# A change to a kernel

A Trainium2 kernel in Tile. Each change is traced through the code before it is run; then its result is given, and at the end why.

## The inputs

From the reference program:

~~~python
D_MODEL = 1024
BATCH = 1
SEQ = 256
DEPTH = 4
GRID_W = 64
CTX_LEN = 256
N_MIXERS = 3
ALPHA = (2 * DEPTH) ** 0.25
BETA = (8 * DEPTH) ** -0.25
LN_EPS = 1e-5
SCAN_BLOCK = 128
S5_GROUP = 16
S5_GROUPS = D_MODEL // S5_GROUP
S5_STATE = 64
ML_INNER = 2 * D_MODEL
ML_HEADS = 4
ML_HEAD_DIM = ML_INNER // ML_HEADS
ML_CONV = 3
CV_KERNEL = 31
FFN_HIDDEN = ((8 * D_MODEL // 3 + 255) // 256) * 256
FFN_CONV = 3
N_S5_LAYERS = (DEPTH + 2) // 3
N_ML_LAYERS = (DEPTH + 1) // 3
N_CV_LAYERS = DEPTH // 3
kernel_name = 'hybrid_s5_mlstm_conformer_prefix_trunk'
F32 = jnp.float32
~~~

The reference program's inputs, by name, type and shape:

~~~text
x: float32 [1, 256, 1024]
c: float32 [1, 1024]
ctx: float32 [1, 256, 1024]
c_ctx: float32 [1024]
mod_w: float32 [4, 1024, 6144]
mod_b: float32 [4, 6144]
post_ln_g: float32 [4, 2, 1024]
post_ln_b: float32 [4, 2, 1024]
ffn_w_gate: float32 [4, 1024, 2816]
ffn_w_up: float32 [4, 1024, 2816]
ffn_conv_w: float32 [4, 3, 3, 2816]
ffn_conv_b: float32 [4, 2816]
ffn_w_down: float32 [4, 2816, 1024]
s5_lambda_re: float32 [2, 2, 64, 64]
s5_lambda_im: float32 [2, 2, 64, 64]
s5_log_dt: float32 [2, 2, 64]
s5_b_re: float32 [2, 2, 64, 64, 16]
s5_b_im: float32 [2, 2, 64, 64, 16]
s5_c_re: float32 [2, 2, 64, 16, 64]
s5_c_im: float32 [2, 2, 64, 16, 64]
s5_d: float32 [2, 1024]
s5_w_glu: float32 [2, 1024, 2048]
s5_b_glu: float32 [2, 2048]
ml_w_up: float32 [1, 1024, 4096]
ml_conv_w: float32 [1, 3, 2048]
ml_conv_b: float32 [1, 2048]
ml_w_q: float32 [1, 2048, 2048]
ml_w_k: float32 [1, 2048, 2048]
ml_w_v: float32 [1, 2048, 2048]
ml_w_gates: float32 [1, 3, 2048, 16]
ml_b_gates: float32 [1, 16]
ml_gn_g: float32 [1, 2048]
ml_skip: float32 [1, 2048]
ml_w_down: float32 [1, 2048, 1024]
cv_w_in: float32 [1, 1024, 2048]
cv_b_in: float32 [1, 2048]
cv_dw_w: float32 [1, 31, 1024]
cv_dw_b: float32 [1, 1024]
cv_ln_g: float32 [1, 1024]
cv_ln_b: float32 [1, 1024]
cv_w_out: float32 [1, 1024, 1024]
cv_b_out: float32 [1, 1024]
~~~

## The kernel

This version passes the check below. Parts that the changes do not touch are left out, as marked.

~~~python
import math
from collections import deque
from contextlib import ExitStack
import numpy as np
import concourse.bass as bass
import concourse.tile as tile
from concourse import mybir
F32 = mybir.dt.float32
F32R = mybir.dt.float32r
AF = mybir.ActivationFunctionType
ALU = mybir.AluOpType
P = 128
D = 1024
DEPTH = 4
KD = D // P
FH = 2816
NF = FH // P
E = 2048
KE = E // P
NH = 4
HD = 512
G = 64
GS = 16
ALPHA = (2 * DEPTH) ** 0.25
EPS = 1e-5
NEG = -1e30
TWO_PI = 2.0 * math.pi
MAGIC = 12582912.0
# ... lines 29 to 31 left out
CTX, LAT = 0, 1
NB = 64 * 64
NH16 = 6
WHL = 5
W32 = 5
NF5 = 8
NKEEP = 3
PE_TAPS = (0, -2, 2, -4, 4, -6, 6)
POOL_TAPS = (-15, 15, -14, 14, -13, 13, -12, 12)
def rd(ap):
    return ap.bitcast(F32)
def view(ap, dims, off=0):
    return bass.AP(tensor=ap.tensor, offset=ap.offset + off, ap=[list(ap.ap[0])] + [list(d) for d in dims])
class Trunk:
    def __init__(self, ctx, tc, A, out):
        self.tc, self.nc, self.A, self.out = tc, tc.nc, A, out
        ep = lambda **k: ctx.enter_context(tc.tile_pool(**k))
        self.cp = ep(name="cp", bufs=1)
# ... lines 50 to 57 left out
        c = self.cp.tile([P, 560], F32, name="consts")
# ... lines 59 to 68 left out
        self.lncol = self.cp.tile([P, 2 * DEPTH, 2, KD], F32, name="lncol")
        nc.sync.dma_start(self.lncol, A["lncol"])
        self.mods = {}
        cc = self.cp.tile([P, KD, 2], F32, name="ccin")
        nc.sync.dma_start(cc, A["cc"])
        self.cs = self.cp.tile([P, KD, 32], F32, name="cs")
# ... lines 75 to 88 left out
    def fill(self, n=1):
        for _ in range(n):
            if self.fillers:
                self.fillers.popleft()()
    def drain(self):
        self.fill(len(self.fillers))
    def mm(self, name="mm"):
        return self.pm.tile([P, 512], F32, tag="mm", name=name)
    def acc(self, name="acc"):
        return self.pa.tile([P, 512], F32, tag="acc", name=name)
    def f5(self, name):
        return self.sp.tile([P, 512], F32, tag="f5", name=name, bufs=NF5)
    def slot(self, name, dt=F32):
        return self.hp.tile([P, 4096], dt, tag="h", name=name, bufs=NH16)
    def quarters(self, name, dt=F32R):
        st = {"n": 0}
        def get(_=None):
            i = st["n"] % 4
            if i == 0:
                st["t"] = self.slot(name, dt).rearrange("p (a n) -> p a n", a=4)
            st["n"] += 1
            q = st["t"][:, i]
            return q.rearrange("p (h n) -> p h n", h=2) if dt == F32R else q
        return get
    def zt(self, name):
        return self.zp.tile([P, D], F32, tag="z", name=name, bufs=4)
    def eng(self, n, rate_g=2.1, base_g=150.0, rate_v=1.04, base_v=70.0):
        v, g = self.load["V"] + n * rate_v + base_v, self.load["G"] + n * rate_g + base_g
        if v <= g:
            self.load["V"] = v
            return self.nc.vector
        self.load["G"] = g
        return self.nc.gpsimd
    def lo(self, out, src, hi, e=None):
        if e is None:
            e = self.lo_pat[self.lo_n % len(self.lo_pat)]
            self.lo_n += 1
        (self.nc.vector if e == "V" else self.nc.gpsimd).tensor_tensor(out=out, in0=src, in1=rd(hi), op=ALU.subtract)
    def split(self, src, hi, lo, e=None, he="A"):
        nc = self.nc
        if he == "A":
            nc.scalar.copy(hi, src)
        elif he == "V":
            nc.vector.tensor_copy(hi, src)
        else:
            nc.gpsimd.tensor_scalar(out=hi, in0=src, scalar1=1.0, scalar2=None, op0=ALU.mult)
        self.lo(lo, src, hi, e)
    def wraw(self, src, tag="w32", bufs=W32):
        w = self.wp.tile([P, 1024], F32, tag=tag, name=tag, bufs=bufs)
        dst = w if len(src.shape) == 2 else w.rearrange("p (k n) -> p k n", k=src.shape[1])
        self.last_w = self.nc.sync.dma_start(dst, src)
        return w
    def wload(self, src):
        w = self.wraw(src)
        hl = self.wp.tile([P, 2, 1024], F32R, tag="whl", name="whl", bufs=WHL)
        self.split(w, hl[:, 0], hl[:, 1])
        return hl
    def mm3(self, ps, wh, wl, xh, xl, first, last):
        mm = self.nc.tensor.matmul
        mm(ps, wh, xh, start=first, stop=False)
        mm(ps, wh, xl, start=False, stop=False)
        self.last_mm = mm(ps, wl, xh, start=False, stop=last)
    def dense(self, outs, X, spans):
        for a, b in spans:
            for ps, hls in outs:
                nk = len(X)
                kc = nk // len(hls)
                for k in range(nk):
                    w = hls[k // kc].rearrange("p h (k n) -> p h k n", k=kc)[:, :, k % kc]
                    x = X[k]
                    self.mm3(ps[:, a:b], w[:, 0], w[:, 1], x[:, 0, a:b], x[:, 1, a:b], k == 0, k == nk - 1)
# ... lines 160 to 178 left out
        def mms(t):
            ts = slice(t * P, (t + 1) * P)
            res = []
            for half in range(2):
                ps = self.acc(f"tl{t}")
                for k in range(nk):
                    w = hls[k][:, :, half * 512:(half + 1) * 512]
                    self.mm3(ps, X[k][:, 0, ts], X[k][:, 1, ts], w[:, 0], w[:, 1], k == 0, k == nk - 1)
                res.append(ps)
            return res
        return self.close(tts, mms, lambda t, r: [emit(t, half, r[half]) for half in range(2)], end)
    def close(self, tts, mms, emit, end, X=None):
        R, z, hdst, nxt = end
        if nxt and X is None:
            X = nxt["begin"]()
        pend, outs = None, []
# ... lines 195 to 216 left out
    def mod_units(self, l, order=(1, 0, 2, 4, 3, 5), ring=("w32", W32), late=False):
        nc, A = self.nc, self.A
        st = {}
        def begin():
            col = self.cp.tile([P, 6, KD, 2], F32, tag="mcol", name=f"mcol{l}", bufs=2)
            self.mods[l] = (col, self.dp.tile([4, D], F32, name=f"grow{l}"))
        def unit(v, k):
            if k == 0:
                mb = self.sp.tile([P, 256], F32, tag="mb", name="mb", bufs=1)
                nc.sync.dma_start(mb, A["modb"][l, v])
                st[v] = (mb, self.mm(f"mod{v}"))
            mb, ps = st[v]
            w = self.wraw(A["modw"][l, k * P:(k + 1) * P, v * D:(v + 1) * D], *ring)
            for q in range(4):
                nc.tensor.matmul(ps[32 * q:32 * q + 32, 0:256], self.cs[:, k, :], w[:, q * 256:(q + 1) * 256],
                                 start=(k == 0), stop=(k == KD - 1), skip_group_check=True)
        def finish(v):
            mb, ps = st.pop(v)
            col, grow = self.mods[l]
            r = self.sp.tile([P, 256], F32, tag="mrow", name=f"mrow{v}", bufs=1)
# ... lines 237 to 252 left out
    def ucols(self, l, sub, fold):
        nc = self.nc
        col, _ = self.mods[l]
# ... lines 256 to 258 left out
        ab = self.cp.tile([P, 2, KD, 2], F32, tag="ucol", name=f"ucol{l}{sub}", bufs=2)
# ... lines 260 to 265 left out
    def ut_pair(self, part, n, cols, X):
# ... lines 267 to 270 left out
        for k in range(KD):
# ... lines 272 to 274 left out
            u = self.sp.tile([P, 256], F32, tag="u2", name="u2", bufs=2)
# ... lines 276 to 284 left out
    def norm(self, dst, src, width, e="A"):
        nc = self.nc
        ns = (width + 511) // 512
        st = self.sp.tile([P, 2, 6], F32, tag="st", name="st", bufs=4)
        for i in range(ns):
            nc.vector.bn_stats(st[:, i, :], src[:, i * 512:(i + 1) * 512])
        mv = self.sp.tile([P, 4], F32, tag="mv", name="mv", bufs=4)
# ... lines 292 to 300 left out
    def rows(self, l, sub, tts):
        nc, A = self.nc, self.A
        blk = self.quarters("rows", F32)
        _, grow = self.mods[l]
        R = {}
# ... lines 306 to 317 left out
        hs = slice(half * 512, half * 512 + 512)
# ... lines 319 to 331 left out
    def post(self, R, z, t, dst):
        nc = self.nc
        if dst(t) is None:
            return
        e, q = (nc.vector, nc.sync) if self.final else (nc.gpsimd, nc.gpsimd)
        for half in range(2):
            hs = slice(half * 512, half * 512 + 512)
            hh = self.f5("hh")
            e.tensor_tensor(out=hh, in0=z[t][:, hs], in1=R["lng"][:, hs], op=ALU.mult)
            e.tensor_tensor(out=hh, in0=hh, in1=R["lnb"][:, hs], op=ALU.add)
            q.dma_start(dst(t)[:, hs], hh)
    def hdram(self, name):
        h = self.dp.tile([4, P, D], F32, name=name)
        return lambda t: h[t]
    def ffn(self, l, X, tts, hsrc, hdst, pool, nxt, mid=None):
# ... lines 347 to 351 left out
        cw = self.sp.tile([P, NF, 10], F32, tag="cw", name="cw", bufs=1)
# ... lines 353 to 371 left out
        def part(f0, f1, first, ts=tts, hook=None):
            def emit(t, half, ps):
                self.resid(R, z, hsrc, t, half, ps, first)
            self.natural([hid[f] for f in range(f0, f1)],
                         lambda half, k: A["fdn"][l, half, f0 + k:f0 + k + 2].rearrange("k p n -> p k n"), ts, emit, hook)
        def end(ts):
            part(12, 18, False, ts)
            return self.tail([hid[f] for f in range(18, 22)], lambda k: A["fdn"][l, :, 18 + k].rearrange("h p n -> p h n"), ts,
                             lambda t, half, ps: self.resid(R, z, hsrc, t, half, ps, False), (R, z, hdst, nxt))
        gu((0, 1), True)
        gu(range(2, 12))
        R = self.rows(l, 1, tts)
# ... lines 384 to 389 left out
        steps = deque(mid(z))
        def hook(n):
            for _ in range(min(n, len(steps))):
                steps.popleft()()
# ... lines 394 to 404 left out
        def tap(out, src, i):
            nc.vector.scalar_tensor_tensor(out=out, in0=src, scalar=w[:, i:i + 1], in1=out, op0=ALU.mult, op1=ALU.add)
# ... lines 407 to 423 left out
    def conformer(self, l, X, hsrc, hdst, pool, nxt):
        nc, A = self.nc, self.A
        V = nc.vector
        hact, dact, yact = self.quarters("hx"), self.quarters("dg"), self.quarters("cvy")
        cw = self.sp.tile([P, KD, 32], F32, tag="cw", name="cvw", bufs=1)
        nc.sync.dma_start(cw, A["cvdw"])
        cb = self.sp.tile([P, KD, 4], F32, tag="cb", name="cvb", bufs=1)
# ... lines 431 to 435 left out
        def span(o):
            return max(0, -o), 256 - max(0, o)
# ... lines 438 to 460 left out
            def prod(dst, o):
                a, b = span(o)
                nc.scalar.activation(s2(dst)[:, :, a:b], s2(hm)[:, :, a + o:b + o], AF.Copy, scale=cw[:, i, o + 15:o + 16])
# ... lines 464 to 499 left out
        Y = []
# ... lines 501 to 513 left out
    def finish(self, l, Y, src, tsrc, hsrc, hdst, nxt, bias=None):
        R = self.rows(l, 0, range(4))
        z = {t: self.zt(f"z{t}") for t in range(4)}
        self.natural(Y[:-4], src, range(4), lambda t, half, ps: self.resid(R, z, hsrc, t, half, ps, True, bias))
        X = self.tail(Y[-4:], tsrc, range(4), lambda t, half, ps: self.resid(R, z, hsrc, t, half, ps, False),
                      (R, z, hdst, nxt))
        return X, z
    def mlstm(self, l, X, hsrc, hdst, pool, nxt):
        nc, A = self.nc, self.A
        V = nc.vector
# ... lines 524 to 526 left out
        mc = self.sp.tile([P, KE, 6], F32, tag="cw", name="mlcol", bufs=1)
        nc.sync.dma_start(mc, A["mlcol"])
        bg = self.sp.tile([8, 2], F32, tag="bg", name="bg", bufs=1)
        nc.sync.dma_start(bg, A["mlbg"])
        dt = lambda n, *s: self.dp.tile([*s, P, 512], F32, name=n)
        xs, bs, vs, ss = dt("xs", KE), dt("bs", KE), dt("vs", NH, 4), dt("ss", NH, 4)
        us = self.dp.tile([KD, P, 2, 512], F32, name="us")
        for k in range(KD):
            nc.sync.dma_start(us[k], rd(X[k]))
        hc = self.sp.tile([P, KE, 2], F32, tag="hc", name="hc", bufs=1)
        V.tensor_scalar(out=hc, in0=mc[:, :, 4:6], scalar1=0.5, scalar2=None, op0=ALU.mult)
# ... lines 538 to 564 left out
        first = [True] * 4
        def gates(which, e, rhs_list, last):
            q = e % 4
            for j, r in enumerate(rhs_list):
                nc.tensor.matmul(gp[32 * q:32 * q + 16, :], wg[:, which, e, :], r, start=first[q],
                                 stop=last and j == len(rhs_list) - 1, skip_group_check=True)
                first[q] = False
# ... lines 572 to 647 left out
        def zunit(n=1):
            for _ in range(n):
                e = next(zn, None)
                if e is None:
                    return
                if not zst:
                    zst["t"] = self.slot("zz").rearrange("p (a n) -> p a n", a=8)
                pz = self.mm("pz")
                self.dense([(pz, [self.wload(A["mlup"][e, 1])])], X2, [(0, 512)])
                th = f5("th")
                nc.scalar.activation(th, pz, AF.Tanh, scale=0.5)
                V.scalar_tensor_tensor(out=zst["t"][:, e % 8], in0=th, scalar=1.0, in1=pz, op0=ALU.add, op1=ALU.mult)
        r8s = self.quarters("r8", F32)
        r8b = deque()
        def r8(name):
            if not r8b:
                q = r8s()
                r8b.extend([q[0:8, 0:512], q[0:8, 512:1024]])
            return r8b.popleft()
# ... lines 667 to 671 left out
        for fold, dst, j in ((self.foldi, gi, 0), (self.foldf, gf, 1)):
# ... lines 673 to 677 left out
        a8 = self.sp.tile([8, 512], F32, tag="a8", name="a8", bufs=1)
        V.tensor_scalar(out=t1, in0=gf, scalar1=-1.0, scalar2=None, op0=ALU.mult)
        V.tensor_tensor(out=t1, in0=t1, in1=gf, op=ALU.min)
        nc.scalar.activation(t2, t1, AF.Exp)
        nc.scalar.activation(t2, t2, AF.Ln, bias=1.0)
        V.tensor_scalar(out=t1, in0=gf, scalar1=0.0, scalar2=None, op0=ALU.min)
        V.tensor_tensor(out=lf, in0=t1, in1=t2, op=ALU.subtract)
        V.memset(t1, 1.0)
        def scan(out, d0, d1, init, op0, op1, bwd):
            if not bwd:
                V.tensor_tensor_scan(out=out, data0=d0, data1=d1, initial=init, op0=op0, op1=op1)
                return
            for a, b in ((0, 256), (256, 512)):
                ini = init if a == 0 else out[:, 0:1]
                rv = lambda x: view(x, [[-1, 256]], off=b - 1)
                V.tensor_tensor_scan(out=rv(out), data0=rv(d0), data1=rv(d1), initial=ini, op0=op0, op1=op1)
        Fb, gb = r8("Fb"), r8("gb")
        def both(dst, tmpb, d0, d1, init, op0, op1):
            scan(dst, d0, d1, init, op0, op1, False)
            scan(tmpb, d0, d1, init, op0, op1, True)
            V.tensor_scalar(out=dst, in0=dst, scalar1=self.dmask[:, 0:1], scalar2=None, op0=ALU.mult)
            V.scalar_tensor_tensor(out=dst, in0=tmpb, scalar=self.dmask[:, 1:2], in1=dst, op0=ALU.mult, op1=ALU.add)
        both(Fc, Fb, t1, lf, 0.0, ALU.mult, ALU.add)
        V.tensor_tensor(out=a8, in0=gi, in1=Fc, op=ALU.subtract)
        both(g8, gb, t1, a8, 0.0, ALU.mult, ALU.max)
        V.tensor_tensor(out=m8, in0=Fc, in1=g8, op=ALU.add)
        nc.scalar.activation(m8, m8, AF.Exp, scale=-1.0)
        V.tensor_scalar(out=g8, in0=g8, scalar1=-1.0, scalar2=None, op0=ALU.mult)
        gm = self.cp.tile([P, 4, 2, 8], F32, name="gm")
# ... lines 707 to 712 left out
        Y = []
        yact = self.quarters("Y")
        def stage_a(hd):
# ... lines 716 to 726 left out
            VV = []
            for s in range(4):
                v = f5("vr")
                nc.sync.dma_start(v, vs[hd, s])
                if s % 2 == 0:
                    v2 = self.wp.tile([P, 2, 1024], F32R, tag="whl", name="V", bufs=WHL)
# ... lines 733 to 736 left out
        def stage_w(hd, t, ab):
# ... lines 738 to 740 left out
            den = self.sp.tile([P, 8], F32, tag="den", name="den", bufs=3)
# ... lines 742 to 771 left out
            return pw
        def stage_t(t, pw, pt):
            for s in range(2 if t < 2 else 4):
                nc.tensor.transpose(pt[s][:, t * P:(t + 1) * P], pw[:, s * P:(s + 1) * P], self.ident)
        def stage_p(pt):
            PT = []
            pact = self.quarters("PT")
            for s in range(4):
                a = 0 if s < 2 else 256
                x = pact()
                self.split(pt[s][:, a:], x[:, 0, a:], x[:, 1, a:], e="V")
                PT.append(x)
            return PT
        def stage_v(t, PT, VV):
            nb = 2 if t < 2 else 4
            ts = slice(t * P, (t + 1) * P)
            ps = self.mm("pv")
            for s in range(nb):
                self.mm3(ps, PT[s][:, 0, ts], PT[s][:, 1, ts], VV[s][:, 0], VV[s][:, 1], s == 0, s == nb - 1)
            n = f5("hn")
            self.norm(n, ps, 512)
            return n
# ... lines 794 to 808 left out
        for hd in range(NH + 1):
# ... lines 810 to 822 left out
            if hd < NH:
                PT = stage_p(pt)
# ... lines 825 to 829 left out
    def s5_small(self, o, blk):
        nc, A = self.nc, self.A
        V = nc.vector
        S = [self.f5(f"s5s{i}").rearrange("p (a n) -> p a n", a=4) for i in range(3)]
        lre, dt, ang, mag = (S[0][:, i] for i in range(4))
        t1, t2, nr, rr = (S[1][:, i] for i in range(4))
        sn, cs_, lim, _ = (S[2][:, i] for i in range(4))
        crci = self.sp.tile([P, 2, 128], F32, tag="crci", name=f"crci{o}", bufs=1)
        cr, ci = crci[:, 0], crci[:, 1]
        for h in range(2):
            hs = slice(64 * h, 64 * h + 64)
            nc.sync.dma_start(lre[hs], A["s5lam"][o, 0])
            nc.sync.dma_start(lim[hs], A["s5lam"][o, 1])
        nc.sync.dma_start(dt, A["s5dt"][o:o + 1].broadcast_to([P, 128]))
        tt = lambda out, a, b, op: V.tensor_tensor(out=out, in0=a, in1=b, op=op)
        ts1 = lambda out, a, s, op: V.tensor_scalar(out=out, in0=a, scalar1=s, scalar2=None, op0=op)
        ts1(lre, lre, -1e-4, ALU.min)
        nc.scalar.activation(dt, dt, AF.Exp)
        tt(t1, lre, dt, ALU.mult)
        nc.scalar.activation(mag, t1, AF.Exp)
        tt(ang, lim, dt, ALU.mult)
        V.tensor_scalar(out=rr, in0=ang, scalar1=1.0 / TWO_PI, scalar2=MAGIC, op0=ALU.mult, op1=ALU.add)
        ts1(rr, rr, MAGIC, ALU.subtract)
        for cst in (C1, C2, C3):
            V.scalar_tensor_tensor(out=ang, in0=rr, scalar=-cst, in1=ang, op0=ALU.mult, op1=ALU.add)
        V.tensor_scalar(out=ang, in0=ang, scalar1=math.pi, scalar2=-math.pi, op0=ALU.min, op1=ALU.max)
        nc.scalar.activation(sn, ang, AF.Sin)
        nc.scalar.activation(cs_, ang, AF.Sin, scale=0.5)
        tt(cs_, cs_, cs_, ALU.mult)
        V.tensor_scalar(out=cs_, in0=cs_, scalar1=-2.0, scalar2=1.0, op0=ALU.mult, op1=ALU.add)
        PW = [blk(f"pw{d}").rearrange("p (k r g) -> p k r g", k=8, r=2) for d in range(2)]
        for d in range(2):
            ds = slice(64 * d, 64 * d + 64)
            tt(PW[d][:, 0, 0], mag[:, ds], cs_[:, ds], ALU.mult)
            tt(PW[d][:, 0, 1], mag[:, ds], sn[:, ds], ALU.mult)
            lbr, lbi = PW[d][:, 0, 0], PW[d][:, 0, 1]
            ts1(nr[:, ds], lbr, -1.0, ALU.add)
            tt(t1[:, ds], nr[:, ds], lre[:, ds], ALU.mult)
            tt(t2[:, ds], lbi, lim[:, ds], ALU.mult)
            tt(cr[:, ds], t1[:, ds], t2[:, ds], ALU.add)
            tt(t1[:, ds], lbi, lre[:, ds], ALU.mult)
            tt(t2[:, ds], nr[:, ds], lim[:, ds], ALU.mult)
            tt(ci[:, ds], t1[:, ds], t2[:, ds], ALU.subtract)
        tt(t1, lre, lre, ALU.mult)
        tt(t2, lim, lim, ALU.mult)
        tt(t1, t1, t2, ALU.add)
        V.reciprocal(mag, t1)
        tt(cr, cr, mag, ALU.mult)
        tt(ci, ci, mag, ALU.mult)
        w = self.f5("pww").rearrange("p (a n) -> p a n", a=2)
        for d in range(2):
            for base, n in ((1, 1), (2, 2), (4, 4)):
                x = PW[d][:, 0:n]
                br = PW[d][:, base - 1, 0].unsqueeze(1).to_broadcast([P, n, 64])
                bi = PW[d][:, base - 1, 1].unsqueeze(1).to_broadcast([P, n, 64])
                dst = PW[d][:, base:base + n]
                w1 = w[:, 0, 0:n * 64].rearrange("p (a n) -> p a n", a=n)
                w2 = w[:, 1, 0:n * 64].rearrange("p (a n) -> p a n", a=n)
                tt(w1, x[:, :, 0], br, ALU.mult)
                tt(w2, x[:, :, 1], bi, ALU.mult)
                tt(dst[:, :, 0], w1, w2, ALU.subtract)
                tt(w1, x[:, :, 0], bi, ALU.mult)
                tt(w2, x[:, :, 1], br, ALU.mult)
                tt(dst[:, :, 1], w1, w2, ALU.add)
        a8 = self.cp.tile([P, 2, 2, 2, 32], F32, tag="s5a8", name=f"s5a8_{o}", bufs=1)
        for g2 in range(2):
            hs = slice(64 * g2, 64 * g2 + 64)
            for d in range(2):
                p8 = PW[d][hs, 7]
                for ri in range(2):
                    V.tensor_copy(a8[hs, 0, d, ri, :], p8[:, 0, g2::2])
                ts1(a8[hs, 1, d, 0, :], p8[:, 1, g2::2], -1.0, ALU.mult)
                V.tensor_copy(a8[hs, 1, d, 1, :], p8[:, 1, g2::2])
        return dict(PW=PW, cr=cr, ci=ci, a8=a8, o=o)
    def s5_load(self, o, b, qb, qc):
        src = self.A["s5q"][o, b]
        if qc is None:
            self.nc.gpsimd.dma_start(qb, src)
            return qb[:, 0:512], qb[:, 512:1024]
        self.nc.sync.dma_start(qb, src[:, 0:512])
        self.nc.sync.dma_start(qc, src[:, 512:1024])
        return qb, qc
    def s5_sign(self, qb, qc, cz, e):
        nc = self.nc
        w4 = lambda x: x.rearrange("p (w d g s) -> p w d g s", w=2, d=2, g=8)
        qb, qc = w4(qb), w4(qc)
        cz = cz.rearrange("p (d g n) -> p d g n", d=2, g=8)
        dst = [view(cz[:, d], [[64, 4], [48, 2], [1, 16]]) for d in range(2)]
        src = [qc[:, 0, d].rearrange("p (i j) s -> p i j s", j=2) for d in range(2)]
        if e is nc.gpsimd:
            for x in (qb[:, 1], qc[:, 0]):
                e.tensor_scalar(out=x, in0=x, scalar1=self.sgn, scalar2=None, op0=ALU.mult)
# ... lines 922 to 927 left out
        for d in range(2):
            nc.scalar.copy(dst[d], src[d])
    def s5_params(self, S, b, qb, qc, cz):
        nc = self.nc
        V = nc.vector
# ... lines 933 to 935 left out
        X = w4(self.f5("s5x"))
        tmp = w4(self.f5("s5xt"))
        bc = lambda x: view(x, [[64, 2], [1, 8], [0, GS]], off=8 * b)
        crb, cib = bc(S["cr"]), bc(S["ci"])
        for w, a, c, op in ((0, 0, 1, ALU.subtract), (1, 1, 0, ALU.add)):
            V.tensor_tensor(out=X[:, w], in0=qb[:, a], in1=crb, op=ALU.mult)
            V.tensor_tensor(out=tmp[:, w], in0=qb[:, c], in1=cib, op=ALU.mult)
            V.tensor_tensor(out=X[:, w], in0=X[:, w], in1=tmp[:, w], op=op)
        return qc, X, cz
    def cmul(self, e, out, pw, ri_off, k0, st, b, X1, X2, n, j0, tmp):
        dims = lambda ri: view(pw, [[1, 8], [st * 128, n], [0, GS]], off=k0 * 128 + ri * 64 + 8 * b)
        xv = lambda x: x.unsqueeze(2).to_broadcast([P, 8, n, GS])
        ov = out.rearrange("p g (j s) -> p g j s", j=8)[:, :, j0:j0 + n]
        tv = tmp.rearrange("p (g j s) -> p g j s", g=8, j=8)[:, :, j0:j0 + n]
        e.tensor_tensor(out=ov, in0=dims(0), in1=xv(X1), op=ALU.mult)
        e.tensor_tensor(out=tv, in0=dims(1), in1=xv(X2), op=ALU.mult)
        e.tensor_tensor(out=ov, in0=ov, in1=tv, op=ALU.subtract)
    def s5_binc(self, S, d, b, X, out, tmp, e):
        out = out.rearrange("p (g n) -> p g n", g=8)
        k0, st, j0, jc = (6, -1, 0, 7) if d == 0 else (0, 1, 1, 0)
        self.cmul(e, out, S["PW"][d], 0, k0, st, b, X[:, 0, d], X[:, 1, d], 7, j0, tmp)
        ov = out.rearrange("p g (j s) -> p g j s", j=8)[:, :, jc]
        if e is self.nc.gpsimd:
            self.nc.scalar.copy(ov, X[:, 0, d])
        else:
            e.tensor_copy(ov, X[:, 0, d])
        return out
    def s5_g(self, S, d, b, qc, out, tmp, e, dgt):
        out = out.rearrange("p (g n) -> p g n", g=8)
        k0, st = (0, 1) if d == 0 else (7, -1)
        self.cmul(e, out, S["PW"][d], 0, k0, st, b, qc[:, 0, d], qc[:, 1, d], 8, 0, tmp)
        (self.nc.gpsimd if e is self.nc.gpsimd else self.nc.sync).dma_start(dgt[b, :, d].rearrange("p (g n) -> p g n", g=8), out)
    def s5_bt(self, Bp, bt):
        nc = self.nc
        for h in range(2):
            tp = self.pre("btp")
            for i in range(4):
                nc.tensor.transpose(tp[:, i * P:(i + 1) * P], Bp[:, h * 4 + i, :], self.ident)
            nc.scalar.copy(bt[:, h * 512:h * 512 + 512], tp)
    def s5_k(self, b, cz, Bp, dcol):
        nc = self.nc
        V = nc.vector
# ... lines 978 to 986 left out
        V.scalar_tensor_tensor(out=kc[:, 112:128], in0=self.diag16, scalar=dcol[:, b:b + 1], in1=kc[:, 112:128],
                               op0=ALU.mult, op1=ALU.add)
        V.tensor_tensor(out=kc[:, 112:128], in0=kc[:, 112:128], in1=kp[:, 128:144], op=ALU.add)
        nc.scalar.copy(kc[:, 128:240], kp[:, 144:256])
        return kc
    def s5_m(self, kc, Mt):
        nc = self.nc
        Mt = Mt.rearrange("p (g n) -> p g n", g=8)
        for j4 in range(2):
            tp = self.mm("mtp")
            for jj in range(4):
                w0 = (7 - (j4 * 4 + jj)) * 16
                nc.tensor.transpose(tp[:, jj * P:(jj + 1) * P], kc[:, w0:w0 + 128], self.ident)
            nc.scalar.copy(view(Mt, [[16, 4], [128, 8], [1, 16]], off=j4 * 64),
                           tp.rearrange("p (j g s) -> p j g s", j=4, g=8))
        return Mt
    def s5_scol(self, cols):
        nc = self.nc
        res = []
        for v, cv in enumerate(cols):
            sc = self.cp.tile([P, 8, KD, 2], F32, tag=f"scol{v}", name=f"scol{v}", bufs=1)
# ... lines 1008 to 1015 left out
    def s5_u(self, part, v, U, scol):
        nc = self.nc
        r = 1 if part == CTX else 0
        for q in range(4):
            ps = self.acc("up")
            rows = slice(32 * q, 32 * q + 32)
            for g in range(16):
                nc.tensor.transpose(ps[:, g * 32:(g + 1) * 32], v[rows, g], self.ident[rows, rows])
            u = U[:, q * 16:(q + 1) * 16].rearrange("p (k g) c -> p k g c", k=2)
            p4 = ps.rearrange("p (k g c) -> p k g c", k=2, g=8)
            sv = lambda x: view(x, [[2, 2], [2 * KD, 8], [0, 32]], off=q * 4 + r)
            nc.vector.tensor_tensor(out=u, in0=p4, in1=sv(scol[0]), op=ALU.mult)
            (nc.gpsimd if q % 2 else nc.vector).tensor_tensor(out=u, in0=u, in1=sv(scol[1]), op=ALU.add)
    def s5_inc(self, part, b, U, bt, ST):
        nc = self.nc
        ps = self.mm("inc")
        for gi in range(8):
            a, e, g2 = gi // 4, (gi % 4) // 2, gi % 2
            for d in range(2):
                q = 2 * d + e
                ov = view(ps[32 * q:32 * q + 32], [[128, 2], [1, 64]], off=a * 256 + g2 * 64)
                nc.tensor.matmul(ov, U[:, 8 * b + gi, :], bt[:, d, gi * P:gi * P + P], start=True, stop=True, skip_group_check=True)
        i1 = self.f5("i1")
        nc.scalar.copy(i1, ps)
        return lambda: self.s5_inct(part, b, i1, ST)
    def s5_inct(self, part, b, i1, ST):
        nc = self.nc
        p2 = self.mm("inct")
        for a in range(2):
            for ri in range(2):
                nc.tensor.transpose(view(p2, [[128, 2], [1, 64]], off=ri * 256 + a * 64),
                                    i1[:, a * 256 + ri * 128:a * 256 + ri * 128 + 128], self.ident)
        moves = [(0, 0, ST[part], 1, 31, 64), (1, 1, ST[part], 31, 31, -64)]
        if part == CTX:
            moves += [(0, 31, ST[LAT], 0, 1, 64), (1, 0, ST[LAT], 0, 1, 64)]
        for d, c0, dst, slot, n, step in moves:
            off = d * 2048 + slot * 64 if dst.shape[1] == 4096 else d * 64
            nc.scalar.copy(view(dst, [[32, 2], [1, 4], [step, n]], off=off + 4 * b),
                           view(p2, [[256, 2], [32, 4], [1, n]], off=d * 128 + c0))
    def s5_mu(self, part, b, U, Mt, Y0):
        nc = self.nc
        ps = self.acc("mu")
        for a in range(2):
            for q in range(4):
                nc.tensor.matmul(ps[32 * q:32 * q + 32, a * P:(a + 1) * P], U[:, 8 * b + 4 * a + q, :], Mt[:, 4 * a + q, :],
                                 start=True, stop=True, skip_group_check=True)
        nc.scalar.copy(Y0[:, 2 * b:2 * b + 2].rearrange("p a n -> p (a n)"), ps[:, 0:256])
    def s5_scan(self, ST, a8, steps):
        for k in steps:
            self.s5_step(self.nc.vector, ST[k // 32], k % 32, ST[(k + 1) // 32], (k + 1) % 32, a8)
    def s5_step(self, e, src, i, dst, j, a, n=1, st=128, c0=0, w=32):
        y1, y2 = (self.sp.tile([P, n * 4 * w], F32, tag=t, name=t, bufs=2) if n == 1 else self.f5(t)[:, 0:n * 4 * w]
                  for t in ("sy1", "sy2"))
        ds = lambda x: 2048 if x.shape[1] == 4096 else 64
        for d in ((0, 1) if n > 1 else (None,)):
            if d is None:
                dims = lambda x, ri=32: [[ds(x), 2], [ri, 2], [1, w]]
                adims, ydims, o, oa, oy = [[64, 2], [32, 2], [1, w]], [[2 * w, 2], [w, 2], [1, w]], lambda x: 0, 0, 0
            else:
                dims = lambda x, ri=32: [[st, n], [ri, 2], [1, w]]
                adims, ydims, o = [[0, n], [32, 2], [1, w]], [[2 * w, n], [w, 2], [1, w]], lambda x: d * ds(x)
                oa, oy = d * 64, d * 2 * n * w
            A8 = [view(a[:, v].rearrange("p d r g -> p (d r g)"), adims, off=oa + c0) for v in range(2)]
            v1, v2 = view(y1, ydims, off=oy), view(y2, ydims, off=oy)
            cur = view(dst, dims(dst), off=o(dst) + j * 64 + c0)
            e.tensor_tensor(out=v1, in0=view(src, dims(src), off=o(src) + i * 64 + c0), in1=A8[0], op=ALU.mult)
            e.tensor_tensor(out=v2, in0=view(src, dims(src, -32), off=o(src) + i * 64 + 32 + c0), in1=A8[1], op=ALU.mult)
            e.tensor_tensor(out=v1, in0=v1, in1=cur, op=ALU.add)
            e.tensor_tensor(out=cur, in0=v1, in1=v2, op=ALU.add)
    def s5_st(self):
        ST = [self.slot(f"ST{i}") for i in range(2)]
        self.nc.vector.memset(ST[0][:, 0:64], 0.0)
        self.nc.vector.memset(ST[0][:, 2048:2112], 0.0)
        return ST
    def s5_sa(self, ST, part):
        nc = self.nc
        SA = self.slot("SA").rearrange("p (d n) -> p d n", d=2)
        for d in range(2):
            for hf in ((0, 1) if d == 0 else (1, 0)):
                for ri in range(2):
                    for g2 in range(2):
                        o, step = (hf * 1024, 64) if d == 0 else (4032 - hf * 1024, -64)
                        src = view(ST[part][64 * g2:64 * g2 + 64], [[step, 16], [1, 32]], off=o + ri * 32)
                        dst = view(SA[64 * ri:64 * ri + 64, d], [[64, 16], [1, 32]], off=hf * 1024 + g2 * 32)
                        nc.scalar.copy(dst, src)
        return SA
    def s5_y(self, part, SA, Y0, dgt, Yx, colmajor, keep={}):
        nc = self.nc
        for ab in range(2):
            yg = self.zt("yg").rearrange("p (j a s) -> p j a s", j=8, a=8)
            for h in range(2):
                b0 = (ab * 2 + h) * 2
                gt = []
                for b in (b0, b0 + 1):
                    g = keep.get(b)
                    if g is None:
                        g = self.wp.tile([P, 2, 1024], F32, tag="whl", name="gt", bufs=WHL)
# ... lines 1113 to 1117 left out
                for a in range(4):
                    b, gi = b0 + a // 2, (a % 2) * 4
                    for d in range(2):
                        for q in range(4):
                            g = 8 * b + gi + q
                            lhs = view(SA[:, d], [[64, 32]], off=(g % 2) * 32 + g // 2)
                            nc.tensor.matmul(ps[32 * q:32 * q + 32, a * P:(a + 1) * P], lhs,
                                             gt[a // 2][:, d, (gi + q) * P:(gi + q + 1) * P],
# ... lines 1126 to 1128 left out
            for e in range(2):
                tp = self.mm("yt")
                for r in range(4):
                    nc.tensor.transpose(tp[:, r * P:(r + 1) * P], yg[:, e * 4 + r].rearrange("p a s -> p (a s)"), self.ident)
                src = view(tp, [[32, 4], [128, 4], [1, 32]])
                if colmajor:
                    dims, off = [[1024, 4], [64, 4], [2, 32]], part * 256 + e
                else:
                    dims, off = [[1024, 4], [1, 4], [8, 32]], part * 256 + e * 4
                self.split(src, view(Yx[ab], dims, off), view(Yx[ab], dims, off + 512), e="V")
    def glu(self, l, o, Yx):
        nc, A = self.nc, self.A
        V = nc.vector
        X = [Yx[k // 4][:, k % 4] for k in range(KD)]
        row = self.quarters("rows", F32)
        g, bias = row("g"), row("bias")
        R = dict(gl=g, gc=g, lng=row("lng"), lnb=row("lnb"))
        _, grow = self.mods[l]
# ... lines 1147 to 1166 left out
            def mms(acc, t, k, w):
                ts = slice(t * P, (t + 1) * P)
                self.mm3(acc, X[k][:, 0, ts], X[k][:, 1, ts], w[:, 0], w[:, 1], k == 0, k == KD - 1)
# ... lines 1170 to 1176 left out
                def chunk(k):
                    if k % 2 == 0:
                        hls[k] = self.wload(A["glu"][o, half, int(gate), k:k + 2].rearrange("k p n -> p k n"))
                    return hls[k - k % 2][:, :, (k % 2) * 512:(k % 2) * 512 + 512]
                def rest(t, ks, ws):
                    for k, w in zip(ks, ws):
                        mms(accs[t], t, k, w)
# ... lines 1184 to 1197 left out
    def s5_dcol(self, o):
        dcol = self.sp.tile([P, KD], F32, tag="dcol", name="dcol", bufs=1)
        self.nc.sync.dma_start(dcol, self.A["s5d"][o])
        return dcol
    def s5_first(self, hsrc, hdst, nxt):
        nc, A, tc = self.nc, self.A, self.tc
        self.pre = self.acc
        V = nc.vector
        zt = self.zt
        dgt = self.dp.tile([8, P, 2, 1024], F32, name="dgt0")
        ST = self.s5_st()
        pA, pB = self.slot("pA"), self.slot("pB")
        cell = lambda p, i: p[:, i * D:i * D + D]
        pw = deque([cell(pA, 0), cell(pA, 1)])
        tv, tg, Gp = cell(pA, 2), cell(pA, 3), cell(pB, 0)
        S = self.s5_small(0, lambda n: pw.popleft())
# ... lines 1214 to 1217 left out
        R, Q = {}, {}
        def load(b):
            Q[b] = self.s5_load(0, b, self.f5("qb"), qcs[b % 2])
        def prep_v(b):
            self.s5_sign(*Q[b], czs[b % 2], V)
            qc, X, cz = self.s5_params(S, b, *Q[b], czs[b % 2])
            R[b] = cz, [self.s5_binc(S, d, b, X, zt("Bp"), tv, V) for d in range(2)]
        def prep_t(b):
            cz, Bp = R[b]
            bt = self.wp.tile([P, 2, 1024], F32, tag="whl", name="bt", bufs=WHL)
            for d in range(2):
                self.s5_bt(Bp[d], bt[:, d])
            R[b] = bt, self.s5_k(b, cz, Bp, dcol)
        keep = {}
        def gload(b):
            nc.gpsimd.dma_start(qcs[2 + b % 2], A["s5q"][0, b, :, 512:1024])
        def gmat(b):
            q = qcs[2 + b % 2]
            nc.gpsimd.tensor_scalar(out=q[:, 0:256], in0=q[:, 0:256], scalar1=self.sgn, scalar2=None, op0=ALU.mult)
            if b + 1 < 8:
                gload(b + 1)
            q = q.rearrange("p (w d g s) -> p w d g s", w=2, d=2, g=8)
            gk = None
            if b >= 8 - NKEEP:
                gk = keep[b] = self.wp.tile([P, 2, 1024], F32, tag="whl", name="gt", bufs=WHL)
            for d in range(2):
                self.s5_g(S, d, b, q, Gp if gk is None else gk[:, d], tg, nc.gpsimd, dgt)
        vs = []
        def vload(part):
            v = self.wp.tile([P, 2048], F32, tag="whl", name="v", bufs=WHL).rearrange("p (g n) -> p g n", g=16)
            nc.sync.dma_start(v, A["v0"][part])
            vs.append(v)
# ... lines 1250 to 1266 left out
        U = [U2[:, 0], U2[:, 1]]
        Y0 = self.slot("Y0").rearrange("p (h a n) -> p h a n", h=2, a=16)
        for part in (CTX, LAT):
# ... lines 1270 to 1272 left out
        for b in range(8):
            bt, kc = R.pop(b)
            tr = [self.s5_inc(part, b, U[part], bt, ST) for part in (CTX, LAT)]
            Mt = self.s5_m(kc, self.wp.tile([P, 1024], F32, tag="w32", name="Mt", bufs=W32))
# ... lines 1277 to 1290 left out
        R = part = None
        for p_ in (CTX, LAT):
# ... lines 1293 to 1295 left out
            SA = self.s5_sa(ST, p_)
# ... lines 1297 to 1312 left out
        X = nxt["begin"]()
        for ps in range(4):
            end = run(ps)
            self.fill(self.nf3)
            if ps == 1:
                nxt["pair"](CTX, zs, X)
            if ps == 2:
                for t in (0, 1):
                    self.post(R, zs, t, hdst)
        return self.close((2, 3), *end, (R, zs, hdst, nxt), X), zs
    def s5_prep_units(self, out):
        o = 1
        dp = lambda n, s: self.dp.tile(s, F32, name=n)
# ... lines 1326 to 1328 left out
        def small():
            pA, pB = self.slot("pA"), self.slot("pB")
            st["c"] = [cell(p, i) for p in (pA, pB) for i in range(4)]
            pw = deque(st["c"][0:2])
            st["S"] = self.s5_small(o, lambda n: pw.popleft())
            st["dcol"] = self.s5_dcol(o)
            out.update(S=st["S"], dbt=dbt, dgt=dgt, dkc=dkc)
        V, GP = self.nc.vector, self.nc.gpsimd
        def load(b):
            qb, qc = self.s5_load(o, b, self.zt("qbc"), None)
            cz = self.f5("s5cz")
            self.s5_sign(qb, qc, cz, GP)
            st[b] = qb, qc, cz
        def params(b):
            st["p"] = self.s5_params(st["S"], b, *st.pop(b))
        def binc(b, d):
            st[f"B{d}"] = self.s5_binc(st["S"], d, b, st["p"][1], st["c"][4 + d], st["c"][2], V)
        def bt(b, d):
            self.s5_bt(st[f"B{d}"], st["c"][6])
            self.nc.scalar.dma_start(dbt[b, :, d], st["c"][6])
        def m(b):
            kc = self.s5_k(b, st["p"][2], [st["B0"], st["B1"]], st["dcol"])
            self.nc.scalar.dma_start(dkc[:, b], kc[:, 0:240])
        def g(b, d):
            self.s5_g(st["S"], d, b, st["p"][0], st["c"][3], self.zt("s5t"), GP, dgt)
        def both(*fs):
            def run():
                for f in fs:
                    f()
            return run
# ... lines 1359 to 1364 left out
        return u
    def s5_part(self, prep, part, z):
        nc, A = self.nc, self.A
        V = nc.vector
        if part == CTX:
            prep["ns"] = self.dp.tile([512, D], F32, name="ns")
            prep["U"] = self.slot("U").rearrange("p (a g c) -> p a g c", a=2, g=G)
            cy = self.sp.tile([P, 128], F32, tag="cy", name="cy", bufs=1)
            ST = prep["ST"] = [self.slot("ST0"), cy]
            V.memset(ST[0][:, 0:64], 0.0)
            V.memset(ST[0][:, 2048:2112], 0.0)
        else:
            ST = prep["ST"]
            cy, ST[LAT] = ST[LAT], self.slot("ST1")
        ns, U = prep["ns"], prep["U"][:, part]
        ring = lambda n: self.wp.tile([P, 2048], F32, tag="whl", name=n, bufs=WHL)
        bts = deque()
        def btload():
            bt = self.wp.tile([P, 2, 1024], F32, tag="whl", name="bt", bufs=WHL)
            self.last_bt = nc.sync.dma_start(bt, prep["dbt"][len(bts)])
            bts.append(bt)
        def start():
            for _ in range(self.npre[part]):
                btload()
            for t in (2 * part, 2 * part + 1):
                nc.sync.dma_start(ns[t * P:(t + 1) * P], z[t])
            if part == CTX:
                w = prep["U"][:, LAT].rearrange("p g c -> p (g c)").rearrange("p (j d) -> p j d", j=8)
                src = bass.AP(tensor=ns.tensor, offset=ns.offset, ap=[[256, 4], [8 * D, 32], [D, 8], [1, 256]])
                nc.sync.dma_start(w, src)
            else:
                w = self.slot("w")[:, 0:2048].rearrange("p (j d) -> p j d", j=8)
                for e in range(2):
                    for q in range(4):
                        src = bass.AP(tensor=ns.tensor, offset=ns.offset + (256 + e) * D + 256 * q,
                                      ap=[[2 * D, 32], [64 * D, 4], [1, 256]])
                        nc.sync.dma_start(w[32 * q:32 * q + 32, 4 * e:4 * e + 4], src)
            prep["w"] = w
        def unit():
            v = ring("v").rearrange("p (g n) -> p g n", g=16)
            nc.scalar.copy(v.rearrange("p g (j s) -> p j g s", j=8), prep["w"].rearrange("p j (g s) -> p j g s", s=GS))
            with self.tc.issue_after(self.last_mm.ins):
                self.s5_u(part, v, U, prep["scol"])
        pend = deque()
        def inc(b):
            if b == len(bts):
                btload()
            pend.append(self.s5_inc(part, b, U, bts[b], ST))
            if b:
                pend.popleft()()
        def scan():
            with self.tc.issue_after(self.last_norm.ins):
                if part == LAT:
                    V.tensor_copy(ST[LAT][:, 0:64], cy[:, 0:64])
                    V.tensor_copy(ST[LAT][:, 2048:2112], cy[:, 64:128])
                self.s5_scan(ST, prep["S"]["a8"], range(0, 31) if part == CTX else range(31, 63))
        steps = [start, unit] + [lambda b=b: inc(b) for b in range(8)] + [lambda: pend.popleft()()]
        if part == CTX:
            prep["scan"] = scan
            return steps
        return steps + [scan]
    def s5_last(self, prep, z, hsrc, hdst, nxt, rest=()):
        nc = self.nc
        zt = self.zt
        c8 = lambda x: x.rearrange("p (g n) -> p g n", g=8)
        lat = self.s5_part(prep, LAT, z)
        lat[0]()
        prep["scan"]()
        lat[1]()
        for f in lat[2:]:
            f()
        ST, U2 = prep["ST"], prep["U"]
        for u in rest:
            u()
        Yk = self.slot("Y0")
        Y0 = Yk[:, 0:2048].rearrange("p (a n) -> p a n", a=16)
        kcs = Yk[:, 2048:3968].rearrange("p (b n) -> p b n", b=8)
        with self.tc.issue_after(self.last_bt.ins):
            nc.sync.dma_start(kcs, prep["dkc"])
        for b in range(8):
            self.s5_mu(LAT, b, U2[:, LAT], self.s5_m(kcs[:, b], zt("mt")), Y0)
        SA = self.s5_sa(ST, LAT)
        Yx = [self.slot(f"Yx{i}", F32R).rearrange("p (q h n) -> p q h n", q=4, h=2) for i in range(2)]
        self.s5_y(LAT, SA, Y0, prep["dgt"], Yx, True)
        R, part = self.glu(3, 1, Yx)
        zs = {t: self.zt(f"z{t}") for t in (2, 3)}
# ... lines 1451 to 1454 left out
    def next_x(self, cols):
        def begin():
            x = self.quarters("X")
            return [x() for k in range(KD)]
        return dict(begin=begin, pair=lambda part, z, X: self.ut_pair(part, z, cols(), X))
    def input_h(self):
        A = self.A
        return lambda t: A["ctx"][t * P:(t + 1) * P] if t < 2 else A["x"][(t - 2) * P:(t - 1) * P]
    def run(self):
# ... lines 1464 to 1466 left out
        hs = [self.input_h()] + [self.hdram(f"h{i}") for i in range(7)] + [out]
        prep = {}
        pool = dict(fill=2, cf=2, m3=29, vf=(2, 0, 0, 0, 0, 0, 0, 0) + (2, 2, 2, 2) * 6, z0=4, a1=4, at=2, zt=((0, 1, 0, 1), (0, 1, 0, 1), (1, 1, 1, 1), (1, 1, 1, 1), (0, 0, 0, 0)))
        pool["vfill"] = lambda: self.s5_prep_units(prep)
        pool["afill"] = lambda: self.mod_units(2)
        nx = lambda l, sub, fold: self.next_x(lambda: self.ucols(l, sub, fold))
# ... lines 1473 to 1476 left out
        m3 = self.mod_units(3, (1, 0, 2, 4, 3, 5))
        m3.insert(19, lambda: prep.update(scol=self.s5_scol(self.ucols(3, 0, 5))))
        self.fillers.extend(m3[:pool["m3"]])
        X, z = self.conformer(2, X, hs[4], hs[5], pool, nx(2, 1, 4))
        h6 = lambda t: hs[6](t) if t >= 2 else None
        _, z = self.ffn(2, X, range(4), hs[5], h6, pool, None, lambda z: self.s5_part(prep, CTX, z))
        X, z = self.s5_last(prep, z, hs[6], hs[7], nx(3, 1, 6), m3[pool["m3"]:])
        self.lo_pat = "VG"
        self.final = True
        self.ffn(3, X, lat, hs[7], hs[8], pool, None)
def layout(I):
    f = lambda n: np.asarray(I[n])
    c = np.ascontiguousarray
    R = {}
# ... lines 1491 to 1510 left out
    cr, ci = (f(n).reshape(2, 2, 8, 8, GS, 64).transpose(0, 2, 5, 1, 3, 4) for n in ("s5_c_re", "s5_c_im"))
# ... lines 1512 to 1552 left out
def kernel(**inputs):
    import concourse.bacc as bacc
    from concourse.bass_utils import run_bass_kernel_spmd
    arrays = {f"in_{n}": np.ascontiguousarray(a) for n, a in layout(inputs).items()}
    nc = bacc.Bacc("TRN2", target_bir_lowering=False, num_devices=1)
    A = {n[3:]: nc.dram_tensor(n, a.shape, mybir.dt.from_np(a.dtype), kind="ExternalInput").ap() for n, a in arrays.items()}
    out = nc.dram_tensor("out", (256, D), F32, kind="ExternalOutput").ap()
    with tile.TileContext(nc, schedule_with_timeline_sim=True) as tc:
        with ExitStack() as ctx:
            Trunk(ctx, tc, A, out).run()
    r = run_bass_kernel_spmd(nc, [arrays], core_ids=[0])
    return np.asarray(r.results[0]["out"]).reshape(1, 256, D)
~~~

## The check

Each version is built for the chip and then run in the instruction-level simulator with its race detector on. The run must end, and the outputs must be finite and agree with the reference within bounds. A version can fail by a data race, a semaphore race, a deadlock, NaN or inf, wrong values, a read of memory that it has not written, or a refusal by the build. The simulator fills memory that was never written with NaN and refuses most reads of bytes that still belong to an earlier tile. Tile gives a tile its slot at its first write; tiles of one tag take their slots in the order in which the code first writes them, while other ready work may be reordered; a deadlock over slots is found when the kernel is built.

## Change 1, to the kernel above

~~~diff
--- before.py
+++ after.py
@@ -891,16 +891,22 @@
                 tt(w1, x[:, :, 0], bi, ALU.mult)
                 tt(w2, x[:, :, 1], br, ALU.mult)
                 tt(dst[:, :, 1], w1, w2, ALU.add)
-        a8 = self.cp.tile([P, 2, 2, 2, 32], F32, tag="s5a8", name=f"s5a8_{o}", bufs=1)
-        for g2 in range(2):
-            hs = slice(64 * g2, 64 * g2 + 64)
-            for d in range(2):
-                p8 = PW[d][hs, 7]
-                for ri in range(2):
-                    V.tensor_copy(a8[hs, 0, d, ri, :], p8[:, 0, g2::2])
-                ts1(a8[hs, 1, d, 0, :], p8[:, 1, g2::2], -1.0, ALU.mult)
-                V.tensor_copy(a8[hs, 1, d, 1, :], p8[:, 1, g2::2])
-        return dict(PW=PW, cr=cr, ci=ci, a8=a8, o=o)
+        a8, a16 = (self.cp.tile([P, 2, 2, 2, 32], F32, tag=t, name=f"{t}_{o}", bufs=1) for t in ("s5a8", "s5a16"))
+        for d in range(2):
+            p8 = PW[d][:, 7]
+            p16 = w[:, d, 0:128].rearrange("p (r g) -> p r g", r=2)
+            tt(w[:, d, 128:192], p8[:, 1], p8[:, 1], ALU.mult)
+            tt(p16[:, 0], p8[:, 0], p8[:, 0], ALU.mult)
+            tt(p16[:, 0], p16[:, 0], w[:, d, 128:192], ALU.subtract)
+            V.scalar_tensor_tensor(out=p16[:, 1], in0=p8[:, 0], scalar=2.0, in1=p8[:, 1], op0=ALU.mult, op1=ALU.mult)
+            for dst, pw in ((a8, p8), (a16, p16))[:1 + o]:
+                for g2 in range(2):
+                    hs = slice(64 * g2, 64 * g2 + 64)
+                    for ri in range(2):
+                        V.tensor_copy(dst[hs, 0, d, ri, :], pw[hs, 0, g2::2])
+                    ts1(dst[hs, 1, d, 0, :], pw[hs, 1, g2::2], -1.0, ALU.mult)
+                    V.tensor_copy(dst[hs, 1, d, 1, :], pw[hs, 1, g2::2])
+        return dict(PW=PW, cr=cr, ci=ci, a8=a8, a16=a16, o=o)
     def s5_load(self, o, b, qb, qc):
         src = self.A["s5q"][o, b]
         if qc is None:
@@ -1045,13 +1051,13 @@
             for ri in range(2):
                 nc.tensor.transpose(view(p2, [[128, 2], [1, 64]], off=ri * 256 + a * 64),
                                     i1[:, a * 256 + ri * 128:a * 256 + ri * 128 + 128], self.ident)
-        moves = [(0, 0, ST[part], 1, 31, 64), (1, 1, ST[part], 31, 31, -64)]
+        moves = [(0, 0, ST[part], 1, 31, 1), (1, 31, ST[part], 1, 31, -1)]
         if part == CTX:
-            moves += [(0, 31, ST[LAT], 0, 1, 64), (1, 0, ST[LAT], 0, 1, 64)]
+            moves += [(0, 31, ST[LAT], 0, 1, 1), (1, 0, ST[LAT], 0, 1, 1)]
         for d, c0, dst, slot, n, step in moves:
             off = d * 2048 + slot * 64 if dst.shape[1] == 4096 else d * 64
-            nc.scalar.copy(view(dst, [[32, 2], [1, 4], [step, n]], off=off + 4 * b),
-                           view(p2, [[256, 2], [32, 4], [1, n]], off=d * 128 + c0))
+            nc.scalar.copy(view(dst, [[32, 2], [1, 4], [64, n]], off=off + 4 * b),
+                           view(p2, [[256, 2], [32, 4], [step, n]], off=d * 128 + c0))
     def s5_mu(self, part, b, U, Mt, Y0):
         nc = self.nc
         ps = self.acc("mu")
@@ -1082,6 +1088,21 @@
             e.tensor_tensor(out=v2, in0=view(src, dims(src, -32), off=o(src) + i * 64 + 32 + c0), in1=A8[1], op=ALU.mult)
             e.tensor_tensor(out=v1, in0=v1, in1=cur, op=ALU.add)
             e.tensor_tensor(out=cur, in0=v1, in1=v2, op=ALU.add)
+    def s5_pairs(self, ST, part, a8, c0, w):
+        V = self.nc.vector
+        self.s5_step(V, ST[part], 1, ST[part], 2, a8, 15, 128, c0, w)
+        if part == CTX:
+            self.s5_step(V, ST[CTX], 31, ST[LAT], 0, a8, 1, 128, c0, w)
+    def s5_scan2(self, ST, part, S):
+        V = self.nc.vector
+        T = ST[part]
+        for m in range(16 if part == CTX else 15):
+            dst, j = (T, 2 * m + 2) if m < 15 else (ST[LAT], 0)
+            self.s5_step(V, T, 2 * m, dst, j, S["a16"])
+            if part == LAT and m in (3, 7, 11):
+                self.s5_step(self.nc.gpsimd, T, 2 * m - 6, T, 2 * m - 5, S["a8"], 4)
+        if part == LAT:
+            self.s5_step(V, T, 24, T, 25, S["a8"], 4)
     def s5_st(self):
         ST = [self.slot(f"ST{i}") for i in range(2)]
         self.nc.vector.memset(ST[0][:, 0:64], 0.0)
@@ -1374,8 +1395,8 @@
             V.memset(ST[0][:, 0:64], 0.0)
             V.memset(ST[0][:, 2048:2112], 0.0)
         else:
-            ST = prep["ST"]
-            cy, ST[LAT] = ST[LAT], self.slot("ST1")
+            cy = prep["ST"][LAT]
+            ST = prep["ST"] = [prep["ST"][CTX], self.slot("ST1")]
         ns, U = prep["ns"], prep["U"][:, part]
         ring = lambda n: self.wp.tile([P, 2048], F32, tag="whl", name=n, bufs=WHL)
         bts = deque()
@@ -1412,13 +1433,18 @@
             pend.append(self.s5_inc(part, b, U, bts[b], ST))
             if b:
                 pend.popleft()()
+            if b in (2, 4, 6):
+                self.s5_pairs(ST, part, prep["S"]["a8"], 4 * b - 8, 8)
+        def last():
+            pend.popleft()()
+            self.s5_pairs(ST, part, prep["S"]["a8"], 24, 8)
         def scan():
             with self.tc.issue_after(self.last_norm.ins):
                 if part == LAT:
                     V.tensor_copy(ST[LAT][:, 0:64], cy[:, 0:64])
                     V.tensor_copy(ST[LAT][:, 2048:2112], cy[:, 64:128])
-                self.s5_scan(ST, prep["S"]["a8"], range(0, 31) if part == CTX else range(31, 63))
-        steps = [start, unit] + [lambda b=b: inc(b) for b in range(8)] + [lambda: pend.popleft()()]
+                self.s5_scan2(ST, part, prep["S"])
+        steps = [start, unit] + [lambda b=b: inc(b) for b in range(8)] + [last]
         if part == CTX:
             prep["scan"] = scan
             return steps
~~~

### Trace

1. Hunks in order.
- `s5_small`: adds a cp tile with tag `s5a16` ([P,2,2,2,32], 1 KiB a partition), and scratch in the f5 tile `w`. The `a8` fill is reordered.
- `s5_inct`: backward moves now step the PSUM source by -1 and the SBUF destination by +64.
- New `s5_pairs` and `s5_scan2`, built on the existing `s5_step` (tags `sy1`, `sy2`, f5).
- `s5_part`: the LAT call builds a new list instead of changing the old one.
- `inc`, new `last`, and `scan`: pair steps at b = 2, 4, 6 and at the end; `s5_scan2` replaces `s5_scan`.

2. Squares in `s5_small`. For each d, `w[:, d, 128:192]` takes im², `p16[:, 0]` takes re² and then subtracts im², and `p16[:, 1]` takes (re·2)·im. That is (A^8)² = A^16. `w` is [P,2,256], so columns 0:128 and 128:192 are disjoint, and its earlier users `w1`, `w2` are finished in program order under Tile's dependencies. All operands are fp32 in SBUF starting at partition 0. The later copies read only one tensor each, so the quadrant rule for two inputs is not touched.

3. Do the fills match the old ones? Before: `PW[d][hs, 7]`, then `[:, 0, g2::2]`. Now: `pw[hs, 0, g2::2]` with `pw = PW[d][:, 7]`. The elements are the same. With o = 0 the slice `[:1 + o]` fills only `a8`, so `a16` of layer 0 has no writer. Who reads it? `s5_first` is partly left out, but the printed `s5_scan` takes only one coefficient tile, and `S["a16"]` is read only in `s5_scan2`, called from `s5_part` with `prep["S"]`, built with o = 1. There `a16` is filled for both d, g2, ri and v. The local name `pw` does not disturb the caller's deque, which lives in another scope.

4. Moves. Old backward: source column 1 to slot 31, ..., column 31 to slot 1. New `(1, 31, ST[part], 1, 31, -1)`: column 31 to slot 1, 30 to 2, ..., 1 to 31. It is the same mapping. The source offset is 128+31, ending at 128+1, inside its 32-column piece; the other dims add at most 256+96. For `cy` (128 wide) offset d·64 and n = 1 remain. ScalarE reads PSUM at element alignment, so the operand's start is legal.

5. Are the columns for a pair step complete when it runs? `inc(b)` pops the transpose of b-1. At b = 2, groups 0 and 1 are moved, writing columns 4b..4b+3 = 0..7; `4 * b - 8` = 0 with w = 8. At b = 4: c0 = 8, groups 2 and 3. At b = 6: c0 = 16. `last` pops group 7 and runs c0 = 24 over columns 24..31. Each column is combined exactly once, after its writes.

6. `s5_pairs`, n = 15, st = 128, w = 8. Sources are slots 1, 3, ..., 29, destinations 2, 4, ..., 30. The y tiles need 15·4·8 = 480 of 512 floats; d = 1 starts at 2·15·8 = 240 and ends at 480. Coefficients use `[[0, n], [32, 2], [1, w]]` at d·64+c0. Each free pattern has three dims. The result is inc'[2m+2] = inc[2m+2] + A8·inc[2m+1]. For CTX the extra n = 1 call takes slot 31 to `cy`: source dims step 2048, highest element 2048+31·64+32+31 = 4095; destination `ds` = 64, offset c0. Both fit. The `sy1` tile is then 32 floats, under a tag whose slot is as large as its largest tile.

7. `s5_scan2` for CTX. m = 0: slot 0 (memset to 0) to 2 with A16. m = 7: 14 to 16. m = 14: 28 to 30. m = 15: 30 to `ST[LAT]` 0. So s[2m+2] = A16·s[2m] + inc', which expands to two old steps. Odd CTX slots stay as bare increments. Does anything read them as states? `s5_last` calls `s5_sa(ST, LAT)` only, and the old crossing step from slot 31 is gone. They are harmless.

8. Which tile does the CTX scan write at m = 15? `s5_last` calls `s5_part(prep, LAT, z)` before `prep["scan"]()`. With the old in-place assignment, the list would hold ST1. Now `ST = prep["ST"] = [prep["ST"][CTX], self.slot("ST1")]` leaves the CTX closure's list with `cy`. `cy` thus gets the crossing state, and the LAT scan copies `cy[:, 0:64]` and `cy[:, 64:128]` to ST1 slot 0. `prep["scan"]()` is traced first, so the copy depends on it. `s5_last` then fetches the new list.

9. `s5_scan2` for LAT. m = 0..14 gives slots 2..30. The GpSimd fill at m = 3 uses sources 0,2,4,6 to 1,3,5,7; m = 7: 8..14 to 9..15; m = 11: 16..22 to 17..23. The last Vector fill takes 24,26,28,30 to 25,27,29,31. All 32 slots are complete, each odd one getting its bare increment plus A8·state. The y tile is 4·4·32 = 512, exactly full.

10. Does the GpSimd fill race with the Vector chain? At m = 3 slot 6 is finished (and slot 8 just issued); Vector later writes 10 and up, while GpSimd writes odd slots 1..7. These bytes are disjoint, and the reads of even slots follow traced writes, for which Tile inserts the semaphores. No PSUM operand goes to GpSimd. The shared port costs only time. Its chained ops act on the same partitions, so each core meets its own data, and Tile tracks the tile accesses besides.

11. Slots. Can the added f5 tiles block? They are written and consumed inside one step; one `i1` stays open across a pair step, against `NF5 = 8`. `issue_after(self.last_norm.ins)` points to an earlier instruction. The hook placement in `ffn` is partly left out, so f5 tiles held there are unseen; no printed line holds one over a step. `prep["S"]` is now read during the layer-2 ffn, but `inc` already needs `prep["dbt"]`, set by the same `out.update`. Growth is 1 KiB a partition; the total cannot be formed.

12. Weighing. The algebra, indices and writers all close. The riskiest new access is the CTX scan's write through `ST[LAT]` at m = 15, closed by the new list in the LAT call. What remains is unseen SBUF room and the never-written layer-0 `a16`, neither shown to fail. The forecast is a pass.

Verdict before the run: it passes the check (chance of passing: 87 in 100).

### Result

The version passed the check.

## Why change 1 passed

A near version read memory that it had not written, or went out of bounds:

~~~text
RuntimeError: Attempt to read data for sbuf tensor ST1_22399 (id: 2395) accessed memory that's potentially conflicting with
  - hid_21174 (line 102, 
~~~

From that version to this one:

~~~diff
--- before.py
+++ after.py
@@ -1396,6 +1396,6 @@
             V.memset(ST[0][:, 2048:2112], 0.0)
         else:
-            ST = prep["ST"]
-            cy, ST[LAT] = ST[LAT], self.slot("ST1")
+            cy = prep["ST"][LAT]
+            ST = prep["ST"] = [prep["ST"][CTX], self.slot("ST1")]
         ns, U = prep["ns"], prep["U"][:, part]
         ring = lambda n: self.wp.tile([P, 2048], F32, tag="whl", name=n, bufs=WHL)
~~~

The weakest point is the sixteenth trip of the CTX scan. With m = 15, `dst, j = (T, 2 * m + 2) if m < 15 else (ST[LAT], 0)` goes through `ST[LAT]`, and `s5_step` also reads that place as `cur` in its third tensor_tensor.

In `s5_last`, `self.s5_part(prep, LAT, z)` runs before `prep["scan"]()`. The near version's `cy, ST[LAT] = ST[LAT], self.slot("ST1")` altered the very list that the CTX closure holds. Trip 15 therefore reads ST1 slot 0, which only the later LAT copies from `cy` fill. The message reports just such a read: a read of ST1, in conflict with `hid`, likely the earlier tile in that `h` slot. That the `cur` operand made it is likely, as the message names no instruction.

`ST = prep["ST"] = [prep["ST"][CTX], self.slot("ST1")]` builds a fresh list. The CTX closure keeps `cy`, whose increments and `s5_pairs` sum are written. The parent kernel could alter the list in place, because its CTX `range(0, 31)` ends with destination slot 31 of ST0 and never indexes `ST[LAT]`. The deciding rule, no read of bytes still belonging to an earlier tile, is the checker's; the aliasing follows from the code.

On a chip. No chip run of this version is shown, and a pass in the simulator leaves that open.

The trace in hindsight. Step 8 decided it: it found that the in-place assignment would leave ST1 in the CTX closure's list and that the new list keeps `cy`. It did not go on to say that `cur` would then be read unwritten; the near run supplies that. Recounted: 2m+2 = 30 at m = 14, the crossing at m = 15, LAT odd slots 1..31 filled in four groups of four, 480 and 512 floats in the y tiles, highest source element 4095. The pass settles the SBUF room and f5 slots that step 11 left open over unseen lines, and the unread layer-0 `a16` of step 3.

To carry over. When a reordered scan makes a deferred closure write through a list entry that it did not index before, check whether a call traced before the closure runs replaces that entry in the shared list, and who wrote the tile it then finds.
